# A change to a kernel

A Trainium2 kernel in raw Bass. Each change is traced through the code before it is run; then its result is given, and at the end why.

## The inputs

From the reference program:

~~~python
D_MODEL = 2048
BATCH = 1
SEQ = 512
DEPTH = 1
CHUNK = 64
WINDOW = 128
WINDOW_CHUNKS = WINDOW // CHUNK
ROPE_THETA = 10000.0
EPS = 1e-6
Q_BLOCK = 128
MASK_VALUE = -1e30
A_HEADS = 16
A_KV_HEADS = 2
A_HEAD_DIM = 64
A_WIDTH = A_HEADS * A_HEAD_DIM
B_HEADS = 8
B_Q_LORA = 512
B_KV_LORA = 256
B_NOPE = 128
B_ROPE = 64
B_V = 128
B_WIDTH = B_HEADS * B_V
MIX_WIDTH = A_WIDTH + B_WIDTH
A_Q_COLS = A_WIDTH
A_K_COLS = A_KV_HEADS * A_HEAD_DIM
A_V_COLS = A_KV_HEADS * A_HEAD_DIM
A_G_COLS = A_WIDTH
B_CQ_COLS = B_Q_LORA
B_CKV_COLS = B_KV_LORA
B_KR_COLS = B_ROPE
B_G_COLS = B_WIDTH
IN_COLS = A_Q_COLS + A_K_COLS + A_V_COLS + A_G_COLS + B_CQ_COLS + B_CKV_COLS + B_KR_COLS + B_G_COLS
kernel_name = "hybrid_swa_sink_mla_gated_block"
_drawn_inputs = setup_inputs
def setup_inputs(seed: int = 0) -> dict:
    key = jax.random.key(seed)
    ks = jax.random.split(key, 10)
    f32 = jnp.float32
    x = jax.random.normal(ks[0], (BATCH, SEQ, D_MODEL), f32)
    norm_in_w = 1.0 + 0.02 * jax.random.normal(ks[1], (D_MODEL,), f32)
    w_in = jax.random.normal(ks[2], (D_MODEL, IN_COLS), f32) * D_MODEL ** -0.5
    sinks_a = jax.random.normal(ks[3], (A_HEADS,), f32)
    q_a_norm_w = 1.0 + 0.02 * jax.random.normal(ks[4], (B_Q_LORA,), f32)
    w_q_b = jax.random.normal(ks[5], (B_Q_LORA, B_HEADS * (B_NOPE + B_ROPE)), f32) * B_Q_LORA ** -0.5
    kv_a_norm_w = 1.0 + 0.02 * jax.random.normal(ks[6], (B_KV_LORA,), f32)
    w_kv_b = jax.random.normal(ks[7], (B_KV_LORA, B_HEADS * (B_NOPE + B_V)), f32) * B_KV_LORA ** -0.5
    w_out = jax.random.normal(ks[8], (MIX_WIDTH, D_MODEL), f32) * MIX_WIDTH ** -0.5
    final_norm_w = 1.0 + 0.02 * jax.random.normal(ks[9], (D_MODEL,), f32)
    return {"x": x, "norm_in_w": norm_in_w, "w_in": w_in, "sinks_a": sinks_a,
            "q_a_norm_w": q_a_norm_w, "w_q_b": w_q_b, "kv_a_norm_w": kv_a_norm_w,
            "w_kv_b": w_kv_b, "w_out": w_out, "final_norm_w": final_norm_w}
def setup_inputs(seed=0):
    import zlib
    import numpy as np
    out = dict(_drawn_inputs(seed))
    spreads = {}
    factors = {'norm_in_w': 8.0,
     'sinks_a': 8.0,
     'q_a_norm_w': 8.0,
     'kv_a_norm_w': 8.0,
     'final_norm_w': 2.786}
    for name, (base, spread) in spreads.items():
        noise = np.random.default_rng([zlib.crc32(name.encode()), seed]).standard_normal(out[name].shape)
        drawn = base * np.exp(spread * noise) if base else spread * noise
        out[name] = __import__('jax').numpy.asarray(drawn.astype(out[name].dtype))
    for name, factor in factors.items():
        out[name] = (out[name] * factor).astype(out[name].dtype)
    return out
~~~

## The kernel

This version passes the check below. Parts that the changes do not touch are left out, as marked.

~~~python
from contextlib import ExitStack
import concourse.bass as bass
import numpy as np
from concourse import mybir
ALU = mybir.AluOpType
ACT = mybir.ActivationFunctionType
AX = mybir.AxisListType
F32 = mybir.dt.float32
F32R = mybir.dt.float32r
BF16 = mybir.dt.bfloat16
P = 128
D_MODEL, SEQ = 2048, 512
CHUNK = 64
EPS = 1e-6
MASK_VALUE = -1e30
A_HEADS, A_KV_HEADS, A_DIM = 16, 2, 64
B_HEADS, B_NOPE, B_ROPE, B_V = 8, 128, 64, 128
Q_LORA, KV_LORA = 512, 256
A_SCALE = A_DIM ** -0.5
B_SCALE = (B_NOPE + B_ROPE) ** -0.5
K_IN = D_MODEL // P
TOK = SEQ // P
A_TILES = A_HEADS * A_DIM // P
B_TILES = B_HEADS * B_V // P
MIX_TILES = A_TILES + B_TILES
CQ_T, CKV_T = Q_LORA // P, KV_LORA // P
CE = 1024
# ... lines 28 to 32 left out
PB0 = GT0 + 32
WO0 = PB0 + 12
CHUNKS = WO0 + 32
RAW, HL = 2, 4
AHEAD = 3
T_CQ, T_QA, T_KR, T_GT = 4, 8, 16, 17
T_PB = T_GT + 16
PAIRS = B_HEADS // 2
PB_TILES = 7
A_QUADS, A_CHUNKS = 4, SEQ // CHUNK
AT_SCORES = [{4: 0, 7: 1, 9: 2, 12: 3}] + [{2: 0, 5: 1, 8: 2, 11: 3}] * 3
AT_TRANSPOSE = [{7: 0, 9: 1, 12: 2, 14: 3}] + [{5: 0, 8: 1, 11: 2, 14: 3}] * 3
AT_PV = [{9: 0, 11: 1, 14: 2, 16: 3}] + [{7: 0, 10: 1, 13: 2, 16: 3}] * 3
Q_SPLIT_AT, GATED_AT, LATENT_AT = 13, 1, 11
B_STEPS = ("S0 F S1 L F S2 T0 F S3 T1 F S4 T2 F S5 F T3 S6 F V0 T4 S7 F T5 F T6 F T7 F").split()
T_BANK = (6, 6, 6, 6, 6, 6, 5, 6)
B_PIECES = [((0, (0, 1)),), ((1, (0, 1)),), ((2, (0, 1)),), ((3, (0, 1)),), ((4, (0, 1)),), ((4, (2, 3)),), ((5, (0, 1)),),
            ((5, (2, 3)),), ((6, (0, 1)),), ((6, (2, 3)),), ()]
CHUNK_OF_TILE = [(2, 2, 2, 2, 0, 1, 1)] + [(0, 0, 0, 0, 1, 2, 2)] * 3
TILE_ORDER = [(4, 5, 6, 0, 3, 1, 2)] + [(0, 1, 2, 3, 4, 5, 6)] * 3
TILE_POS = [{j: n for n, j in enumerate(order)} for order in TILE_ORDER]
SPLIT = [{j: n for n, j in enumerate(j for j in order if j != 4)} for order in TILE_ORDER]
B_SPLITS = {1: 0, 2: 1, 3: 2, 4: 3, 8: 5, 10: 6}
B_CHUNKS = {0: 0, 5: 1, 6: 2}
B_ROTARY = {6: 0, 7: 1}
M_AT = {1: 1, 2: 2, 4: 3, 5: 4, 7: 5, 9: 6}
OUT_PIECES = [2, 1, 1, 1, 1, 1, 2, 2, 2, 1, 2]
def build(nc, w_stream, x_t, x_nat, gains, final_w, tables, out):
    with ExitStack() as ctx:
        def sem(name):
            return ctx.enter_context(nc.semaphore(name))
        def bank(name):
            return ctx.enter_context(nc.psum_tensor(name, [P, 512], F32))
        base = (nc.sbuf_base + 31) // 32 * 32
        place = [base]
        def at(name, shape, dt, offset):
            return nc.alloc_sbuf_tensor_at(name, shape, dt, offset=offset)
        def region(nbytes):
            start = place[0]
            place[0] += (nbytes + 31) // 32 * 32
            return start
# ... lines 74 to 76 left out
        KB = 1024
# ... lines 78 to 83 left out
        mixed = at("mixed", [P, MIX_TILES, SEQ], F32, r_mixed)
# ... lines 85 to 104 left out
        gate_tmp = at("gate_tmp", [P, 2, SEQ], F32, r_rot)
        cos_b = [at("cos_b0", [P, SEQ], F32, r_x + 48 * KB), at("cos_b", [P, SEQ], F32, r_rot)]
        sin_b = [at("sin_b0", [P, SEQ], F32, r_x + 50 * KB), at("sin_b", [P, SEQ], F32, r_rot + 2048)]
# ... lines 108 to 117 left out
        t2 = at("t2", [P, SEQ], F32, r_tmp + 2048)
# ... lines 119 to 136 left out
        for par, r in enumerate((r_x, r4)):
# ... lines 138 to 148 left out
        B = [bank(f"bank{i}") for i in range(8)]
        def turned(w):
            u, n = w % 8, P * (w % 4 + 1)
            return B[T_BANK[u]][:, 0:n]
# ... lines 153 to 156 left out
        gains_landed, tables_landed, rot_landed = sem("gains_landed"), sem("tables_landed"), sem("rot_landed")
# ... lines 158 to 160 left out
        proj_done, proj_evac, gate_evac = sem("proj_done"), sem("proj_evac"), sem("gate_evac")
# ... lines 162 to 166 left out
        a_turned, a_pt_hi, a_pt_lo, a_pv, a_out = sem("a_turned"), sem("a_pt_hi"), sem("a_pt_lo"), sem("a_pv"), sem("a_out")
        gate_silu, gated = sem("gate_silu"), sem("gated")
        cqs_split, b_hi, b_lo = sem("cqs_split"), sem("b_hi"), sem("b_lo")
        b_rot_evac, b_rot, b_rot_hi, b_rot_lo = sem("b_rot_evac"), sem("b_rot"), sem("b_rot_hi"), sem("b_rot_lo")
        b_scores, b_max, b_exp, b_recip, b_probs = sem("b_scores"), sem("b_max"), sem("b_exp"), sem("b_recip"), sem("b_probs")
        b_turned, b_pt_hi, b_pt_lo, b_pv, b_out = sem("b_turned"), sem("b_pt_hi"), sem("b_pt_lo"), sem("b_pv"), sem("b_out")
# ... lines 173 to 198 left out
        def _(pool):
            def low_part(c, s):
                pool.wait_ge(w_hi_ready, c + 1)
                pool.tensor_tensor(w_lo[:, s % HL, :], w_raw[:, s % RAW, :], w_hi[:, s % HL, :].bitcast(F32), ALU.subtract)\
                    .then_inc(w_lo_ready, 1)
            def b_tile_low(p, j):
                n, par = 6 * p + SPLIT[p][j], p % 2
                pool.wait_ge(b_hi, n + 1)
                src = b_tmp[:, n % 2, :]
                if j in (1, 2):
                    dst, hi = vb_lo[par][:, 2 * j - 2:2 * j, :], vb_hi[par][:, 2 * j - 2:2 * j, :]
                    src = src.rearrange("p (a b) -> p a b", a=2)
                else:
                    dst, hi = (kn_lo, kn_hi) if j in (0, 3) else (qn_lo, qn_hi)
                    dst, hi = dst[par][:, j in (3, 6), :], hi[par][:, j in (3, 6), :]
                pool.tensor_tensor(dst, src, hi.bitcast(F32), ALU.subtract).then_inc(b_lo, 1)
            def mixed_low(j):
                pool.wait_ge(m_hi, j + 1)
                if j == 6:
                    pool.wait_ge(b_lo, 6 * PAIRS)
                pool.tensor_tensor(mx_lo[j][:, :, :], mixed[:, 2 * j:2 * j + 2, :], mx_hi[j][:, :, :].bitcast(F32), ALU.subtract)\
                    .then_inc(m_lo_pool, 1)
            b_head = PB0 + AHEAD + 3
            pool.wait_ge(w_lo_ready, 1)
            for c in range(1, HL):
                low_part(c, c)
            with pool.Fori(1, b_head // HL) as i:
                for s in range(HL):
                    low_part(HL * i + s, s)
            for c in range(b_head // HL * HL, b_head):
                low_part(c, c)
            for p in range(PAIRS):
                for f in range(len(B_PIECES)):
                    if p < PAIRS - 1:
                        if f in B_SPLITS:
                            b_tile_low(p + 1, B_SPLITS[f])
                        if f in B_CHUNKS:
# ... lines 236 to 250 left out
            with pool.Fori(0, 3) as n:
                for s in range(8):
                    low_part(8 * n + (head + s), head + s)
                    if s == 4:
                        pool.wait_ge(y_landed, 16 * 4)
                        for t in range(TOK):
                            pool.wait_ge(o_squared, 4 * n + (t + 2))
                            cols = bass.ds(SEQ * n, SEQ)
                            pool.tensor_tensor(y[:, t, cols], y[:, t, cols], fw[:, cols], ALU.mult).then_inc(o_gained, 1)
        @block.scalar
        def _(act):
            def high_part(c, s):
                act.wait_ge(w_landed[s % RAW], 8 * (c - s % RAW) + 16)
                if not isinstance(c, int) or c >= HL:
                    act.wait_ge(w_used, c - (HL - 1))
                act.activation(w_hi[:, s % HL, :], w_raw[:, s % RAW, :], ACT.Copy).then_inc(w_hi_ready, 1)
            def x_parts(j):
                act.wait_ge(x_landed[j % 2], 16 * (j // 2 + 1))
                for h in range(2):
                    k = 2 * j + h
                    ins = act.activation(x_hi[:, k, :], xs[:, j % 2, SEQ * h:SEQ * h + SEQ], ACT.Copy, scale=g_in[:, k:k + 1])
                ins.then_inc(x_hi_ready, 1)
                if j >= 3:
                    act.wait_ge(x_summed, j - 2)
                act.activation(acc[:, :] if j == 0 else sq[:, j % 2, :], xs[:, j % 2, :], ACT.Square).then_inc(x_squared, 1)
# ... lines 276 to 279 left out
            def preload(func):
                act.activation(preloaded[:, :], eps[:, :], func)
# ... lines 282 to 291 left out
            def root(n, total, width):
                act.wait_ge(norm_total, n)
                act.wait_ge(consts_set, 1)
                act.activation(t2[:, :], total, ACT.Sqrt, bias=eps[:, :], scale=1.0 / width).then_inc(norm_root, 1)
# ... lines 296 to 313 left out
            def a_split_k(t):
                act.wait_ge(a_scores, 4 * t)
                act.activation(ks_hi[:, CHUNK:], k_dup[:, t // 2, :], ACT.Copy).then_inc(a_kv_hi, 1)
            def a_split_v(t):
                act.wait_ge(a_pv, 4 * t + 1)
                g = t // 2
                act.activation(va[:, :, 0, :], v_f[:, :, 64 * g:64 * g + 64], ACT.Copy).then_inc(a_kv_hi, 1)
            def a_split_q(t):
                act.wait_ge(a_scores, 4 * t)
                for e in range(2):
                    h = slice(64 * e, 64 * e + 64)
                    act.activation(qs[h, :, :, e, :], mixed[h, 2 * t:2 * t + 2, :].rearrange("p m (c q) -> p m c q", q=CHUNK), ACT.Copy)\
                        .then_inc(a_q_hi, 1)
            def a_exps(t, u):
                slot = u % 2
                act.wait_ge(a_turned, A_QUADS * t + u + 1)
                act.wait_ge(a_shift, A_QUADS * t + u + 1)
                st = st_a[:, slot, :, :]
                for k in range(4):
                    act.activation(pa[:, slot, k, :], B[4 + slot][:, P * k:P * k + P], ACT.Exp,
                                   bias=st[:, 1, k:k + 1], scale=A_SCALE, accum_out=st[:, 3, k:k + 1])
                act.activation(st[:, 4, :], st[:, 2, :], ACT.Exp).then_inc(a_exp, 1)
            def a_pt_high(t, u):
                act.wait_ge(a_turned, A_QUADS * t + u + 3)
                act.wait_ge(a_pv, A_QUADS * t + u + 1)
                act.activation(pta_hi[:, :], B[6][:, :], ACT.Copy).then_inc(a_pt_hi, 1)
            def a_low_halves(t, i):
                act.wait_ge(a_pv, A_QUADS * t + i + 2)
                by_head = B[7][:, :].rearrange("p (c m e q) -> p e m c q", c=2, m=2, e=2)
                act.activation(o_low[0:64, :, :, :], by_head[64:128, 0], ACT.Copy)
                act.activation(o_low[64:128, :, :, :], by_head[0:64, 1], ACT.Copy).then_inc(a_low, 1)
# ... lines 345 to 350 left out
            for t in range(4):
                for hf in range(17):
# ... lines 353 to 368 left out
                    if hf == 12 and t == 3:
                        act.wait_ge(w_used, GT0 + 30)
                        act.dma_start(cos_b[0][:, :], tables[:, P:P + SEQ]).then_inc(rot_landed, 16)
                        act.dma_start(sin_b[0][:, :], tables[:, P + SEQ:P + 2 * SEQ]).then_inc(rot_landed, 16)
                if t == 1:
                    a_split_v(2)
                for ct in range(4):
                    act.wait_ge(gate_evac, 4 * t + (TOK + ct + 1))
                    dst = gate_tmp[:, ct, :] if ct < 2 else mixed[:, 2 * t + A_TILES + ct - 2, :]
                    act.activation(dst, dst, ACT.Silu).then_inc(gate_silu, 1)
            def b_rotary_high(p):
                par = p % 2
                act.wait_ge(b_rot, p + 1)
                act.activation(qr[par][0:64, 0, :], t3[0:64, :], ACT.Copy, scale=B_SCALE)
                act.activation(qr[par][64:128, 1, :], t3[64:128, :], ACT.Copy, scale=B_SCALE).then_inc(b_rot_hi, 1)
            def b_tile_high(p, j):
                idx, n = PB_TILES * p + TILE_POS[p][j], 6 * p + SPLIT[p][j]
                par, bk = p % 2, B[idx % 4]
                scale = B_SCALE if j >= 5 else 1.0
                act.wait_ge(proj_done, T_PB + idx + 1)
                if p > 0:
                    act.wait_ge(b_lo, n - 1)
                    act.activation(b_tmp[:, n % 2, :], bk[:, :], ACT.Copy, scale=scale)
                if j in (1, 2):
                    dst, src = vb_hi[par][:, 2 * j - 2:2 * j, :], bk[:, :].rearrange("p (a b) -> p a b", a=2)
                else:
                    dst, src = {0: kn_hi, 3: kn_hi, 5: qn_hi, 6: qn_hi}[j][par][:, {0: 0, 3: 1, 5: 0, 6: 1}[j], :], bk[:, :]
                act.activation(dst, src, ACT.Copy, scale=scale).then_inc(b_hi, 1)
            def b_expo(w):
                u = w % 8
                n = P * (u % 4 + 1)
                act.wait_ge(b_turned, w + 1)
                act.wait_ge(b_max, w + 1)
                act.activation(pb[:, u % 4, 0:n], B[4 + u % 2][:, 0:n], ACT.Exp, bias=st_b[:, u % 4, 0:1],
                               accum_out=st_b[:, u % 4, 2:3]).then_inc(b_exp, 1)
            def b_pt_high(w):
                i = w % 4
                act.wait_ge(b_turned, w + 5)
                if i == 0:
                    act.wait_ge(b_pv, w // 4 + 1)
                act.activation(ptb_hi[:, 0:i + 1, P * i:P * i + P], turned(w).rearrange("p (a b) -> p a b", a=i + 1),
                               ACT.Copy).then_inc(b_pt_hi, 1)
            def mixed_high(j):
                if j == 0:
                    act.wait_ge(lat_lo, 2 + CQ_T)
                elif j < 4 or j == 6:
                    act.wait_ge(b_pv, 7)
                elif j < 6:
                    act.wait_ge(proj_done, T_PB + PAIRS * PB_TILES)
                elif j == 7:
                    act.wait_ge(b_pv, 9)
                if j >= 4:
                    act.wait_ge(b_out, 2 * (j - 4) + 3)
                act.activation(mx_hi[j][:, :, :], mixed[:, 2 * j:2 * j + 2, :], ACT.Copy).then_inc(m_hi, 1)
            act.wait_ge(w_used, PB0)
            b_tile_high(0, 5)
            b_rotary_high(0)
# ... lines 426 to 428 left out
            for j in (0, 3):
                b_tile_high(0, j)
            preload(ACT.Exp)
            for j in (1, 2):
                b_tile_high(0, j)
            high_part(PB0 + AHEAD + 2, PB0 + AHEAD + 2)
            act.wait_ge(gated, 8)
            act.dma_start(cos_b[1][:, :], tables[:, P:P + SEQ]).then_inc(rot_landed, 16)
            act.dma_start(sin_b[1][:, :], tables[:, P + SEQ:P + 2 * SEQ]).then_inc(rot_landed, 16)
            for p in range(PAIRS):
                f = 0
                for step in B_STEPS:
                    w = 8 * p + (int(step[1]) if step[0] in "ST" else 0)
                    if step[0] == "S":
                        b_expo(w)
                    elif step[0] == "T":
                        b_pt_high(w)
                    elif step[0] == "F":
                        if p < PAIRS - 1:
                            if f == 8:
                                b_rotary_high(p + 1)
                            if f in B_SPLITS:
                                b_tile_high(p + 1, B_SPLITS[f])
                            if f in B_CHUNKS:
                                c = PB0 + 3 * (p + 1) + B_CHUNKS[f] + AHEAD
                                high_part(c, c)
# ... lines 455 to 471 left out
            def out_squares(n):
                for t in range(TOK):
                    act.wait_ge(o_evac, 4 * n + (t + 5))
                    act.wait_ge(o_squared, 4 * n + (t + 1))
                    act.activation(junk[:, :], y[:, t, bass.ds(SEQ * n, SEQ)], ACT.Square, accum_out=sumsq[:, t, bass.ds(n, 1)]).then_inc(o_squared, 1)
# ... lines 477 to 498 left out
        def _(dve):
# ... lines 500 to 537 left out
            def rotate_terms(src, cos, sin, count, evac=proj_evac):
                dve.tensor_tensor(t1[:, :], src[:, :], cos[:, :], ALU.mult)
                for q in range(4):
                    o = q ^ 1
                    ins = dve.tensor_tensor(t2[32 * q:32 * q + 32, :], src[32 * o:32 * o + 32, :], sin[32 * q:32 * q + 32, :], ALU.mult)
                ins.then_inc(evac, 1)
                dve.wait_ge(evac, count)
# ... lines 545 to 600 left out
            def a_maxima(t, u):
                slot, n = u % 2, A_QUADS * t + u
                st = st_a[:, slot, :, :]
                of_quad = bass.ds(4 * t, 4)
                dve.wait_ge(a_scores, n + 1)
                dve.reduce_max(st[:, 0, :], B[4 + slot][:, :].rearrange("p (a b) -> p a b", a=4), AX.X).then_inc(a_max, 1)
                dve.wait_ge(a_max, 2 * n + 1)
                dve.scalar_tensor_tensor(out=st[:, 1, :], in0=st[:, 0, :], scalar=-A_SCALE, op0=ALU.mult,
                                         in1=neg_sinks[:, of_quad], op1=ALU.min).then_inc(a_max, 1)
                dve.wait_ge(a_max, 2 * n + 2)
                dve.tensor_tensor(st[:, 2, :], st[:, 1, :], sinks[:, of_quad], ALU.add).then_inc(a_shift, 1)
            def a_normalise(t, u):
                slot, n = u % 2, A_QUADS * t + u
                st = st_a[:, slot, :, :]
                dve.wait_ge(a_exp, n + 3)
                dve.tensor_tensor(st[:, 5, :], st[:, 3, :], st[:, 4, :], ALU.add).then_inc(a_recip, 1)
                dve.wait_ge(a_recip, 2 * n + 1)
                dve.reciprocal(st[:, 5, :], st[:, 5, :]).then_inc(a_recip, 1)
                dve.wait_ge(a_recip, 2 * n + 2)
                dve.tensor_tensor(pa[:, slot, :, :], pa[:, slot, :, :], st[:, 5, :].unsqueeze(2).to_broadcast([P, 4, P]), ALU.mult)\
                    .then_inc(a_probs, 1)
            def a_pt_low(t, u):
                dve.wait_ge(a_pt_hi, A_QUADS * t + u + 1)
                dve.tensor_tensor(pta_lo[:, :], B[6][:, :], pta_hi[:, :].bitcast(F32), ALU.subtract).then_inc(a_pt_lo, 1)
            def a_take(t, i):
                dve.wait_ge(a_low, A_QUADS * t + i + 1)
                by_head = B[7][:, :].rearrange("p (c m e q) -> p e m c q", c=2, m=2, e=2)
                for e in range(2):
                    h = slice(64 * e, 64 * e + 64)
                    out_e = mixed[h, bass.ds(2 * t, 2), P * i:P * i + P].rearrange("p m (c q) -> p m c q", c=2)
                    ins = dve.tensor_tensor(out_e, by_head[h, e], o_low[h, :, :, :], ALU.add)
                ins.then_inc(a_out, 1)
            dve.wait_ge(rotated, 10)
            dve.tensor_copy(kr_hi[:, :], t3[:, :]).then_inc(lat_hi, 1)
            dve.wait_ge(lat_hi, 2)
            dve.tensor_tensor(kr_lo[:, :], t3[:, :], kr_hi[:, :].bitcast(F32), ALU.subtract).then_inc(lat_lo, 1)
            def a_split_k(t):
                dve.wait_ge(a_kv_hi, t + 1)
                dve.tensor_tensor(ks_lo[:, CHUNK:], k_dup[:, t // 2, :], ks_hi[:, CHUNK:].bitcast(F32), ALU.subtract).then_inc(a_kv_lo, 1)
            def a_split_v(t):
                dve.wait_ge(a_kv_hi, t + 2)
                g = t // 2
                dve.tensor_tensor(va[:, :, 1, :], v_f[:, :, 64 * g:64 * g + 64], va[:, :, 0, :].bitcast(F32), ALU.subtract)\
                    .then_inc(a_kv_lo, 1)
            def a_split_q(t):
                for e in range(2):
                    h, o = slice(64 * e, 64 * e + 64), slice(64 - 64 * e, 128 - 64 * e)
                    dve.wait_ge(a_q_hi, 2 * t + e + 1)
                    ins = dve.tensor_tensor(qs[o, :, :, e, :], mixed[h, 2 * t:2 * t + 2, :].rearrange("p m (c q) -> p m c q", q=CHUNK),
                                            qs[h, :, :, e, :].bitcast(F32), ALU.subtract)
                ins.then_inc(a_q_lo, 1)
            def gate(t):
                for ct in range(2):
                    dve.wait_ge(gate_silu, 4 * t + ct + 1)
                    dve.wait_ge(a_out, 4 * t + 5)
                    dve.tensor_tensor(mixed[:, 2 * t + ct, :], mixed[:, 2 * t + ct, :], gate_tmp[:, ct, :], ALU.mult).then_inc(gated, 1)
            a_split_k(0)
            a_split_q(0)
            for t in range(4):
                last = None
                for hf in range(17):
                    if hf == GATED_AT and t > 0:
                        gate(t - 1)
                    if last is not None and (hf in AT_TRANSPOSE[t] or hf - 2 in AT_SCORES[t] or hf in AT_SCORES[t]):
                        a_normalise(t, last)
                        last = None
                    if hf in AT_TRANSPOSE[t]:
                        a_pt_low(t, AT_TRANSPOSE[t][hf])
                    if hf in AT_PV[t] and hf < 16:
                        a_take(t, AT_PV[t][hf])
# ... lines 671 to 683 left out
                for ct in range(4):
                    dve.wait_ge(proj_done, 4 * t + (T_GT + ct + 1))
                    if ct < 2 and t > 0:
                        dve.wait_ge(gated, 2 * t)
                    dst = gate_tmp[:, ct, :] if ct < 2 else mixed[:, 2 * t + A_TILES + ct - 2, :]
                    dve.tensor_tensor(dst, B[ct][:, :], rstd[:, :], ALU.mult).then_inc(gate_evac, 1)
                    if ct == 1:
                        a_take(t, AT_PV[t][16])
            def b_rotary(p, part):
                if part == 0:
                    bk, own = B[(PB_TILES * p + TILE_POS[p][4]) % 4], min(p, 1)
                    dve.wait_ge(proj_done, T_PB + PB_TILES * p + TILE_POS[p][4] + 1)
                    dve.wait_ge(rot_landed, 32 * own + 32)
                    if p > 0:
                        dve.wait_ge(b_rot_lo, p)
                    dve.tensor_tensor(t1[:, :], bk[:, :], cos_b[own][:, :], ALU.mult)
                    for q in range(4):
                        o = q ^ 1
                        ins = dve.tensor_tensor(t2[32 * q:32 * q + 32, :], bk[32 * o:32 * o + 32, :], sin_b[own][32 * q:32 * q + 32, :], ALU.mult)
                    ins.then_inc(b_rot_evac, 1)
                else:
                    dve.wait_ge(b_rot_evac, p + 1)
                    dve.tensor_tensor(t3[:, :], t1[:, :], t2[:, :], ALU.add).then_inc(b_rot, 1)
            def b_tile_low(j):
                par, bk = 0, B[TILE_POS[0][j] % 4]
                dve.wait_ge(b_hi, SPLIT[0][j] + 1)
                if j >= 5:
                    hi, lo = qn_hi[0][:, j - 5, :], qn_lo[0][:, j - 5, :]
                    dve.scalar_tensor_tensor(out=lo, in0=bk[:, :], scalar=B_SCALE, op0=ALU.mult, in1=hi.bitcast(F32), op1=ALU.subtract)\
                        .then_inc(b_lo, 1)
                    return
                if j in (1, 2):
                    dst, hi, src = vb_lo[par][:, 2 * j - 2:2 * j, :], vb_hi[par][:, 2 * j - 2:2 * j, :], bk[:, :].rearrange("p (a b) -> p a b", a=2)
                else:
                    dst, hi, src = kn_lo[par][:, j // 3, :], kn_hi[par][:, j // 3, :], bk[:, :]
                dve.tensor_tensor(dst, src, hi.bitcast(F32), ALU.subtract).then_inc(b_lo, 1)
            def b_rotary_low(p):
                par = p % 2
                dve.wait_ge(b_rot_hi, p + 1)
                dve.scalar_tensor_tensor(out=qr[par][64:128, 0, :], in0=t3[0:64, :], scalar=B_SCALE, op0=ALU.mult,
                                         in1=qr[par][0:64, 0, :].bitcast(F32), op1=ALU.subtract)
                dve.scalar_tensor_tensor(out=qr[par][0:64, 1, :], in0=t3[64:128, :], scalar=B_SCALE, op0=ALU.mult,
                                         in1=qr[par][64:128, 1, :].bitcast(F32), op1=ALU.subtract).then_inc(b_rot_lo, 1)
            def b_maxima(w):
                u = w % 8
                n = P * (u % 4 + 1)
                dve.wait_ge(b_scores, w + 1)
                dve.reduce_max(st_b[:, u % 4, 0:1], B[4 + u % 2][:, 0:n], AX.X, negate=True).then_inc(b_max, 1)
            def b_normalise(w):
                u = w % 8
                n = P * (u % 4 + 1)
                dve.wait_ge(b_exp, w + 3)
                dve.reciprocal(st_b[:, u % 4, 3:4], st_b[:, u % 4, 2:3]).then_inc(b_recip, 1)
                dve.wait_ge(b_recip, w + 1)
                dve.tensor_scalar(pb[:, u % 4, 0:n], pb[:, u % 4, 0:n], st_b[:, u % 4, 3:4], None, ALU.mult).then_inc(b_probs, 1)
            def b_pt_low(w):
                i = w % 4
                dve.wait_ge(b_pt_hi, w + 1)
                dve.tensor_tensor(ptb_lo[:, 0:i + 1, P * i:P * i + P], turned(w).rearrange("p (a b) -> p a b", a=i + 1),
                                  ptb_hi[:, 0:i + 1, P * i:P * i + P].bitcast(F32), ALU.subtract).then_inc(b_pt_lo, 1)
            def b_take(head):
                dve.wait_ge(b_pv, head + 2)
                m = mixed[:, A_TILES + head, :]
                dve.tensor_tensor(m, B[7][:, :], m, ALU.mult).then_inc(b_out, 1)
            for part in range(2):
                b_rotary(0, part)
            b_tile_low(5)
            b_rotary_low(0)
            b_tile_low(6)
            gate(3)
            for j in (0, 3, 1, 2):
                b_tile_low(j)
            dve.wait_ge(gate_silu, 16)
            for p in range(PAIRS):
                f, late = 0, None
                for step in B_STEPS:
# ... lines 760 to 773 left out
                    elif step == "L":
                        if p > 0:
                            b_take(2 * p - 1)
                        continue
                    else:
                        if p < PAIRS - 1:
                            if f in B_ROTARY:
                                b_rotary(p + 1, B_ROTARY[f])
                            if f == 8:
                                b_rotary_low(p + 1)
                        if f == 9:
                            b_take(2 * p)
                        f += 1
                    if late is not None:
                        b_normalise(late)
                        late = None
            b_take(B_HEADS - 1)
            dve.wait_ge(m_hi, 8)
            dve.tensor_tensor(mx_lo[7][:, :, :], mixed[:, 14:16, :], mx_hi[7][:, :, :].bitcast(F32), ALU.subtract).then_inc(m_lo, 1)
            dve.wait_ge(y0_landed, 16)
            def residual(n, t):
                dve.wait_ge(o_done, 4 * n + (t + 1))
                ys = y[:, t, bass.ds(SEQ * n, SEQ)]
                dve.tensor_tensor(ys, B[t][:, :], ys, ALU.add).then_inc(o_evac, 1)
# ... lines 798 to 803 left out
            for t in range(TOK):
# ... lines 805 to 813 left out
                ys = y[:, t, 2 * SEQ:3 * SEQ]
                dve.tensor_scalar(ys, ys, fin[:, t, 2:3], None, ALU.mult).then_inc(o_scaled, 1)
        @block.tensor
        def _(pe):
            def three(dst, ah, al, bh, bl, start, stop, frees_chunk=False):
                ins = pe.matmul(dst, ah, bh, start=start, stop=False)
                if frees_chunk:
                    ins.then_inc(w_used, 1)
                pe.matmul(dst, al, bh, start=False, stop=False)
                return pe.matmul(dst, ah, bl, start=False, stop=stop)
            def columns(s, banks, tiles, ks, frees_chunk, width=SEQ):
                for ct in tiles:
                    for n, k in enumerate(ks):
                        o = width * n + P * ct
                        ins = three(B[banks[ct]][:, :], w_hi[:, s % HL, o:o + P], w_lo[:, s % HL, o:o + P],
                                    x_hi[:, k, :], x_lo[:, k, :], k == 0, k == K_IN - 1, frees_chunk and ct == tiles[0] and n == 0)
                    if ks[-1] == K_IN - 1:
                        ins.then_inc(proj_done, 1)
# ... lines 832 to 900 left out
            def a_transpose(t, u):
                slot = u % 2
                pe.wait_ge(a_probs, A_QUADS * t + u + 1)
                pe.wait_ge(a_pt_lo, A_QUADS * t + u + 1)
                for k in range(4):
                    ins = pe.transpose(B[6][:, P * k:P * k + P], pa[:, slot, k, :], ident[:, :])
                ins.then_inc(a_turned, 1)
            def a_product(t, i):
                pe.wait_ge(a_pt_lo, A_QUADS * t + i + 2)
                pe.wait_ge(a_out, A_QUADS * t + i + 1)
                if i == 0:
                    pe.wait_ge(a_kv_lo, t // 2 * 2 + 2)
                for c in range(2):
                    v, of_chunk = va[:, 2 * i + c, :, :].rearrange("p a b -> p (a b)"), slice(2 * P * c, 2 * P * c + 2 * P)
                    pe.matmul(B[7][:, of_chunk], v, pta_hi[:, of_chunk], start=c == 0, stop=False)
                    ins = pe.matmul(B[7][:, of_chunk], v, pta_lo[:, of_chunk], start=False, stop=c == 1)
                ins.then_inc(a_pv, 1)
# ... lines 918 to 937 left out
                a_product(t, AT_PV[t][16])
            def bank_free(idx):
                if idx < 4:
                    pe.wait_ge(gate_evac, 4 * 4 + idx + 1)
                    return
                p, pos = divmod(idx - 4, PB_TILES)
                j = TILE_ORDER[p][pos]
                if j == 4:
                    pe.wait_ge(b_rot_evac, p + 1)
                elif p == 0:
                    pe.wait_ge(b_lo, SPLIT[0][j] + 1)
                else:
                    pe.wait_ge(b_hi, 6 * p + SPLIT[p][j] + 1)
            def b_project(p, j, ks):
                idx = PB_TILES * p + TILE_POS[p][j]
                bk = B[idx % 4]
                c = PB0 + 3 * p + CHUNK_OF_TILE[p][j]
                slot = c % HL
                last = ks[-1] == (CKV_T if j < 4 else CQ_T) - 1
                if ks[0] == 0:
                    bank_free(idx)
                    pe.wait_ge(w_lo_ready, c + 1)
                if j in (1, 2):
                    for tt in range(2):
                        tok = 2 * (j - 1) + tt
                        for k in ks:
                            o = 512 + 256 * k
                            ins = three(bk[:, 256 * tt:256 * tt + 256], ckv_hi[:, k, P * tok:P * tok + P], ckv_lo[:, k, P * tok:P * tok + P],
                                        w_hi[:, slot, o:o + 256], w_lo[:, slot, o:o + 256], k == 0, k == CKV_T - 1)
                else:
                    rhs_hi, rhs_lo = (ckv_hi, ckv_lo) if j < 4 else (cqs_hi, cqs_lo)
                    step = P if j == 4 else 2 * P
                    for k in ks:
                        o = step * k + (P if j in (3, 6) else 0)
                        if p == 0 and j == 4:
                            pe.wait_ge(lat_lo, 3 + k)
                        ins = three(bk[:, :], w_hi[:, slot, o:o + P], w_lo[:, slot, o:o + P], rhs_hi[:, k, :], rhs_lo[:, k, :],
                                    k == 0, last and k == ks[-1], k == 0 and j in (0, 4, 5))
                if last:
                    ins.then_inc(proj_done, 1)
            def b_score(w):
                h, i, par = w % 8 // 4, w % 4, w // 8 % 2
                n = P * (i + 1)
                pe.wait_ge(b_exp, w + 1)
                if w % 8 == 1 and w > 1:
                    pe.wait_ge(b_pt_lo, w - 1)
                if i == 0:
                    pe.wait_ge(b_rot_lo, w // 8 + 1)
                    pe.wait_ge(b_lo, 3 + h if w < 8 else 6 * (w // 8) + 5 + h)
                dst = B[4 + w % 2][:, 0:n]
                q = slice(P * i, P * i + P)
                pe.matmul(dst, qr[par][:, h, q], kr_hi[:, 0:n], start=True, stop=False)
                pe.matmul(dst, qr[par][:, h, q], kr_lo[:, 0:n], start=False, stop=False)
                three(dst, qn_hi[par][:, h, q], qn_lo[par][:, h, q], kn_hi[par][:, h, 0:n], kn_lo[par][:, h, 0:n], False, False)
                pe.matmul(B[4 + w % 2][:, n - CHUNK:n], ident_bf[:, :], mask_bf[:, 1, 0, :], start=False, stop=True).then_inc(b_scores, 1)
            def b_transpose(w):
                pe.wait_ge(b_probs, w + 1)
                if w % 8 == 7:
                    pe.wait_ge(b_pt_lo, w)
                elif w % 8 == 6:
                    pe.wait_ge(b_exp, w + 4)
                else:
                    pe.wait_ge(b_pt_lo, w + 1)
                for kt in range(w % 4 + 1):
                    ins = pe.transpose(turned(w)[:, P * kt:P * kt + P], pb[:, w % 4, P * kt:P * kt + P], ident[:, :])
                ins.then_inc(b_turned, 1)
            def b_product(head):
                h, par = head % 2, head // 2 % 2
                pe.wait_ge(b_pt_lo, 4 * head + 5)
                pe.wait_ge(b_out, head + 1)
                if head == 0:
                    pe.wait_ge(a_out, 17)
                    pe.wait_ge(b_lo, 6)
                for kt in range(TOK):
                    v = slice(P * h, P * h + P)
                    ins = three(B[7][:, P * kt:SEQ], vb_hi[par][:, kt, v], vb_lo[par][:, kt, v],
                                ptb_hi[:, kt, P * kt:SEQ], ptb_lo[:, kt, P * kt:SEQ], kt == 0, kt == TOK - 1)
                ins.then_inc(b_pv, 1)
            def mixed_split(s):
                if s < 7:
                    pe.wait_ge(m_lo_pool, s + 1)
                else:
                    pe.wait_ge(m_lo, 1)
            def out_rows(n, s, t, frees_chunk):
                slot = (WO0 + s) % HL
                for kk in range(2):
                    ins = three(B[t][:, :], mx_hi[s][:, kk, P * t:P * t + P], mx_lo[s][:, kk, P * t:P * t + P],
                                w_hi[:, slot, SEQ * kk:SEQ * kk + SEQ], w_lo[:, slot, SEQ * kk:SEQ * kk + SEQ],
                                s == 0 and kk == 0, s == 7 and kk == 1, frees_chunk and kk == 0)
                if s == 7:
                    ins.then_inc(o_done, 1)
            for j in TILE_ORDER[0]:
                b_project(0, j, (0, 1) if j < 4 else (0, 1, 2, 3))
            for p in range(PAIRS):
                f = 0
                for step in B_STEPS:
                    if step[0] == "S":
                        b_score(8 * p + int(step[1]))
# ... lines 1036 to 1038 left out
                        b_product(2 * p)
                    elif step == "L":
                        if p > 0:
                            b_product(2 * p - 1)
                    else:
                        if p < PAIRS - 1:
                            if p == 0 and f == 0:
                                pe.wait_ge(b_lo, 6)
                            for j, ks in B_PIECES[f]:
                                b_project(p + 1, j, ks)
                        else:
                            done = sum(OUT_PIECES[:f])
                            for piece in range(done, done + OUT_PIECES[f]):
# ... lines 1052 to 1060 left out
            def out_chunks(n, chunks):
                for s in chunks:
                    pe.wait_ge(w_lo_ready, 8 * n + (WO0 + s + 1))
                    mixed_split(s)
                    for t in range(TOK):
                        if s == 0:
                            pe.wait_ge(o_evac, 4 * n + (t + 1))
                        out_rows(n, s, t, t == 0)
# ... lines 1069 to 1077 left out
def laid_out_weights(w_in, w_q_b, w_kv_b, w_out):
    def cols(*parts):
        return np.concatenate(parts, axis=1)
    def chunked(w, ks):
        k, c = w.shape
        return w.reshape(k // (P * ks), ks, P, c).transpose(0, 2, 1, 3).reshape(-1, P, ks * c)
# ... lines 1084 to 1086 left out
    stream = [chunked(cols(a_k, a_v, b_ckv), 2), chunked(b_cq, 2), chunked(a_q[:, 0:SEQ], 2), chunked(a_q[:, SEQ:], 2),
              chunked(cols(b_kr, b_kr), 8)]
# ... lines 1089 to 1094 left out
    for p in range(B_HEADS // 2):
        h = slice(2 * p, 2 * p + 2)
        kn = chunked(kv[:, h, :B_NOPE].reshape(KV_LORA, -1), 2)
        v = chunked(kv[:, h, B_NOPE:].reshape(KV_LORA, -1), 2)
        qn = chunked(q[:, h, :B_NOPE].reshape(Q_LORA, -1), 4)
        qr = chunked(q[:, h, B_NOPE:].reshape(Q_LORA, -1), 4)
        parts = [np.concatenate([kn, v], axis=2), np.concatenate([qr, pad], axis=2), qn]
        stream += parts[1:] + parts[:1] if p == 0 else parts
    for n in range(4):
        stream.append(chunked(w_out[:, SEQ * n:SEQ * n + SEQ], 2))
    stream = np.concatenate(stream, axis=0)
    assert stream.shape == (CHUNKS, P, CE)
    return np.ascontiguousarray(stream)
def rotary_tables():
    half = A_DIM // 2
    inv_freq = np.float32(1) / (np.float32(10000.0) ** (np.arange(0, A_DIM, 2, dtype=np.float32) / np.float32(A_DIM)))
    ang = np.arange(SEQ, dtype=np.float32)[None, :] * inv_freq.astype(np.float32)[:, None]
    cos, sin = np.cos(ang.astype(np.float64)), np.sin(ang.astype(np.float64))
    assert half == 32 and A_DIM == B_ROPE
    cos = np.concatenate([cos] * 4, axis=0)
    sin = np.concatenate([-sin, sin] * 2, axis=0)
    return np.ascontiguousarray(np.concatenate([np.eye(P), cos, sin], axis=1).astype(np.float32))
def kernel(x, norm_in_w, w_in, sinks_a, q_a_norm_w, w_q_b, kv_a_norm_w, w_kv_b, w_out, final_norm_w):
# ... lines 1118 to 1132 left out
    args = [nc.dram_tensor(name, a.shape, mybir.dt.from_np(a.dtype), kind="ExternalInput").ap() for name, a in arrays.items()]
    args.append(nc.dram_tensor("out", (1, SEQ, D_MODEL), F32, kind="ExternalOutput").ap())
# ... lines 1135 to 1138 left out
~~~

## The check

Each version is built for the chip and then run in the instruction-level simulator with its race detector on. The run must end, and the outputs must be finite and agree with the reference within bounds. A version can fail by a data race, a semaphore race, a deadlock, NaN or inf, wrong values, a read of memory that it has not written, or a refusal by the build. The simulator fills memory that was never written with NaN and refuses most reads of bytes that still belong to an earlier tile.

## Change 1, to the kernel above

~~~diff
--- before.py
+++ after.py
@@ -44,17 +44,18 @@
 AT_TRANSPOSE = [{7: 0, 9: 1, 12: 2, 14: 3}] + [{5: 0, 8: 1, 11: 2, 14: 3}] * 3
 AT_PV = [{9: 0, 11: 1, 14: 2, 16: 3}] + [{7: 0, 10: 1, 13: 2, 16: 3}] * 3
 Q_SPLIT_AT, GATED_AT, LATENT_AT = 13, 1, 11
-B_STEPS = ("S0 F S1 L F S2 T0 F S3 T1 F S4 T2 F S5 F T3 S6 F V0 T4 S7 F T5 F T6 F T7 F").split()
-T_BANK = (6, 6, 6, 6, 6, 6, 5, 6)
-B_PIECES = [((0, (0, 1)),), ((1, (0, 1)),), ((2, (0, 1)),), ((3, (0, 1)),), ((4, (0, 1)),), ((4, (2, 3)),), ((5, (0, 1)),),
-            ((5, (2, 3)),), ((6, (0, 1)),), ((6, (2, 3)),), ()]
-CHUNK_OF_TILE = [(2, 2, 2, 2, 0, 1, 1)] + [(0, 0, 0, 0, 1, 2, 2)] * 3
-TILE_ORDER = [(4, 5, 6, 0, 3, 1, 2)] + [(0, 1, 2, 3, 4, 5, 6)] * 3
-TILE_POS = [{j: n for n, j in enumerate(order)} for order in TILE_ORDER]
-SPLIT = [{j: n for n, j in enumerate(j for j in order if j != 4)} for order in TILE_ORDER]
-B_SPLITS = {1: 0, 2: 1, 3: 2, 4: 3, 8: 5, 10: 6}
-B_CHUNKS = {0: 0, 5: 1, 6: 2}
-B_ROTARY = {6: 0, 7: 1}
+B_STEPS = ("S0 F S1 L F S2 T0 F S3 T1 F S4 T2 F S5 T3 F S6 F V0 T4 S7 F T5 F T6 F T7 F").split()
+B_PIECES = [((4, (0, 1)),), ((4, (2, 3)),), ((5, (0, 1)),), ((5, (2, 3)),), ((6, (0, 1)),), ((6, (2, 3)),), ((0, (0, 1)),),
+            ((3, (0, 1)),), ((1, (0, 1)),), ((2, (0, 1)),), ()]
+CHUNK_OF_TILE = (2, 2, 2, 2, 0, 1, 1)
+TILE_ORDER = (4, 5, 6, 0, 3, 1, 2)
+TILE_POS = {j: n for n, j in enumerate(TILE_ORDER)}
+SPLIT = {j: n for n, j in enumerate(j for j in TILE_ORDER if j != 4)}
+B_SPLITS = {4: 5, 6: 6, 7: 0, 8: 3, 9: 1, 10: 2}
+B_CHUNKS = {1: 0, 3: 1, 6: 2}
+B_ROTARY = {2: (0,), 3: (1,), 4: (2,), 5: (3, 4), 6: (5,)}
+B_ROTARY_HIGH, B_ROTARY_LOW = 7, 8
+T_BANK = (6, 6, 7, 6, 6, 6, 5, 6)
 M_AT = {1: 1, 2: 2, 4: 3, 5: 4, 7: 5, 9: 6}
 OUT_PIECES = [2, 1, 1, 1, 1, 1, 2, 2, 2, 1, 2]
 def build(nc, w_stream, x_t, x_nat, gains, final_w, tables, out):
@@ -202,7 +203,7 @@
                 pool.tensor_tensor(w_lo[:, s % HL, :], w_raw[:, s % RAW, :], w_hi[:, s % HL, :].bitcast(F32), ALU.subtract)\
                     .then_inc(w_lo_ready, 1)
             def b_tile_low(p, j):
-                n, par = 6 * p + SPLIT[p][j], p % 2
+                n, par = 6 * p + SPLIT[j], p % 2
                 pool.wait_ge(b_hi, n + 1)
                 src = b_tmp[:, n % 2, :]
                 if j in (1, 2):
@@ -226,6 +227,11 @@
                 for s in range(HL):
                     low_part(HL * i + s, s)
             for c in range(b_head // HL * HL, b_head):
+                if c == b_head - 1:
+                    for ct in range(2):
+                        pool.wait_ge(gate_silu, 12 + ct + 1)
+                        pool.wait_ge(a_out, 12 + 5)
+                        pool.tensor_tensor(mixed[:, 6 + ct, :], mixed[:, 6 + ct, :], gate_tmp[:, ct, :], ALU.mult).then_inc(gated, 1)
                 low_part(c, c)
             for p in range(PAIRS):
                 for f in range(len(B_PIECES)):
@@ -382,7 +388,7 @@
                 act.activation(qr[par][0:64, 0, :], t3[0:64, :], ACT.Copy, scale=B_SCALE)
                 act.activation(qr[par][64:128, 1, :], t3[64:128, :], ACT.Copy, scale=B_SCALE).then_inc(b_rot_hi, 1)
             def b_tile_high(p, j):
-                idx, n = PB_TILES * p + TILE_POS[p][j], 6 * p + SPLIT[p][j]
+                idx, n = PB_TILES * p + TILE_POS[j], 6 * p + SPLIT[j]
                 par, bk = p % 2, B[idx % 4]
                 scale = B_SCALE if j >= 5 else 1.0
                 act.wait_ge(proj_done, T_PB + idx + 1)
@@ -432,9 +438,6 @@
             for j in (1, 2):
                 b_tile_high(0, j)
             high_part(PB0 + AHEAD + 2, PB0 + AHEAD + 2)
-            act.wait_ge(gated, 8)
-            act.dma_start(cos_b[1][:, :], tables[:, P:P + SEQ]).then_inc(rot_landed, 16)
-            act.dma_start(sin_b[1][:, :], tables[:, P + SEQ:P + 2 * SEQ]).then_inc(rot_landed, 16)
             for p in range(PAIRS):
                 f = 0
                 for step in B_STEPS:
@@ -444,8 +447,12 @@
                     elif step[0] == "T":
                         b_pt_high(w)
                     elif step[0] == "F":
+                        if p == 0 and f == 1:
+                            act.wait_ge(gated, 8)
+                            act.dma_start(cos_b[1][:, :], tables[:, P:P + SEQ]).then_inc(rot_landed, 16)
+                            act.dma_start(sin_b[1][:, :], tables[:, P + SEQ:P + 2 * SEQ]).then_inc(rot_landed, 16)
                         if p < PAIRS - 1:
-                            if f == 8:
+                            if f == B_ROTARY_HIGH:
                                 b_rotary_high(p + 1)
                             if f in B_SPLITS:
                                 b_tile_high(p + 1, B_SPLITS[f])
@@ -661,7 +668,8 @@
                 for hf in range(17):
                     if hf == GATED_AT and t > 0:
                         gate(t - 1)
-                    if last is not None and (hf in AT_TRANSPOSE[t] or hf - 2 in AT_SCORES[t] or hf in AT_SCORES[t]):
+                    before_split = hf == Q_SPLIT_AT and t < 3
+                    if last is not None and (before_split or hf in AT_TRANSPOSE[t] or hf - 2 in AT_SCORES[t] or hf in AT_SCORES[t]):
                         a_normalise(t, last)
                         last = None
                     if hf in AT_TRANSPOSE[t]:
@@ -690,23 +698,25 @@
                     if ct == 1:
                         a_take(t, AT_PV[t][16])
             def b_rotary(p, part):
+                bk, own = B[(PB_TILES * p + TILE_POS[4]) % 4], min(p, 1)
                 if part == 0:
-                    bk, own = B[(PB_TILES * p + TILE_POS[p][4]) % 4], min(p, 1)
-                    dve.wait_ge(proj_done, T_PB + PB_TILES * p + TILE_POS[p][4] + 1)
+                    dve.wait_ge(proj_done, T_PB + PB_TILES * p + TILE_POS[4] + 1)
                     dve.wait_ge(rot_landed, 32 * own + 32)
                     if p > 0:
                         dve.wait_ge(b_rot_lo, p)
                     dve.tensor_tensor(t1[:, :], bk[:, :], cos_b[own][:, :], ALU.mult)
-                    for q in range(4):
-                        o = q ^ 1
-                        ins = dve.tensor_tensor(t2[32 * q:32 * q + 32, :], bk[32 * o:32 * o + 32, :], sin_b[own][32 * q:32 * q + 32, :], ALU.mult)
-                    ins.then_inc(b_rot_evac, 1)
+                elif part <= 4:
+                    q = part - 1
+                    o = q ^ 1
+                    ins = dve.tensor_tensor(t2[32 * q:32 * q + 32, :], bk[32 * o:32 * o + 32, :], sin_b[own][32 * q:32 * q + 32, :], ALU.mult)
+                    if part == 4:
+                        ins.then_inc(b_rot_evac, 1)
                 else:
                     dve.wait_ge(b_rot_evac, p + 1)
                     dve.tensor_tensor(t3[:, :], t1[:, :], t2[:, :], ALU.add).then_inc(b_rot, 1)
             def b_tile_low(j):
-                par, bk = 0, B[TILE_POS[0][j] % 4]
-                dve.wait_ge(b_hi, SPLIT[0][j] + 1)
+                par, bk = 0, B[TILE_POS[j] % 4]
+                dve.wait_ge(b_hi, SPLIT[j] + 1)
                 if j >= 5:
                     hi, lo = qn_hi[0][:, j - 5, :], qn_lo[0][:, j - 5, :]
                     dve.scalar_tensor_tensor(out=lo, in0=bk[:, :], scalar=B_SCALE, op0=ALU.mult, in1=hi.bitcast(F32), op1=ALU.subtract)\
@@ -745,12 +755,11 @@
                 dve.wait_ge(b_pv, head + 2)
                 m = mixed[:, A_TILES + head, :]
                 dve.tensor_tensor(m, B[7][:, :], m, ALU.mult).then_inc(b_out, 1)
-            for part in range(2):
+            for part in range(6):
                 b_rotary(0, part)
             b_tile_low(5)
             b_rotary_low(0)
             b_tile_low(6)
-            gate(3)
             for j in (0, 3, 1, 2):
                 b_tile_low(j)
             dve.wait_ge(gate_silu, 16)
@@ -777,9 +786,9 @@
                         continue
                     else:
                         if p < PAIRS - 1:
-                            if f in B_ROTARY:
-                                b_rotary(p + 1, B_ROTARY[f])
-                            if f == 8:
+                            for part in B_ROTARY.get(f, ()):
+                                b_rotary(p + 1, part)
+                            if f == B_ROTARY_LOW:
                                 b_rotary_low(p + 1)
                         if f == 9:
                             b_take(2 * p)
@@ -941,17 +950,17 @@
                     pe.wait_ge(gate_evac, 4 * 4 + idx + 1)
                     return
                 p, pos = divmod(idx - 4, PB_TILES)
-                j = TILE_ORDER[p][pos]
+                j = TILE_ORDER[pos]
                 if j == 4:
                     pe.wait_ge(b_rot_evac, p + 1)
                 elif p == 0:
-                    pe.wait_ge(b_lo, SPLIT[0][j] + 1)
+                    pe.wait_ge(b_lo, SPLIT[j] + 1)
                 else:
-                    pe.wait_ge(b_hi, 6 * p + SPLIT[p][j] + 1)
+                    pe.wait_ge(b_hi, 6 * p + SPLIT[j] + 1)
             def b_project(p, j, ks):
-                idx = PB_TILES * p + TILE_POS[p][j]
+                idx = PB_TILES * p + TILE_POS[j]
                 bk = B[idx % 4]
-                c = PB0 + 3 * p + CHUNK_OF_TILE[p][j]
+                c = PB0 + 3 * p + CHUNK_OF_TILE[j]
                 slot = c % HL
                 last = ks[-1] == (CKV_T if j < 4 else CQ_T) - 1
                 if ks[0] == 0:
@@ -983,7 +992,7 @@
                     pe.wait_ge(b_pt_lo, w - 1)
                 if i == 0:
                     pe.wait_ge(b_rot_lo, w // 8 + 1)
-                    pe.wait_ge(b_lo, 3 + h if w < 8 else 6 * (w // 8) + 5 + h)
+                    pe.wait_ge(b_lo, 6 * (w // 8) + 3 + h)
                 dst = B[4 + w % 2][:, 0:n]
                 q = slice(P * i, P * i + P)
                 pe.matmul(dst, qr[par][:, h, q], kr_hi[:, 0:n], start=True, stop=False)
@@ -992,10 +1001,13 @@
                 pe.matmul(B[4 + w % 2][:, n - CHUNK:n], ident_bf[:, :], mask_bf[:, 1, 0, :], start=False, stop=True).then_inc(b_scores, 1)
             def b_transpose(w):
                 pe.wait_ge(b_probs, w + 1)
-                if w % 8 == 7:
+                if T_BANK[w % 8] == 5:
+                    pe.wait_ge(b_exp, w + 4)
+                elif T_BANK[w % 8] == 7:
+                    pe.wait_ge(b_out, w // 4 + 1)
+                    pe.wait_ge(a_out, 17)
+                elif w > 0 and T_BANK[(w - 1) % 8] != 6:
                     pe.wait_ge(b_pt_lo, w)
-                elif w % 8 == 6:
-                    pe.wait_ge(b_exp, w + 4)
                 else:
                     pe.wait_ge(b_pt_lo, w + 1)
                 for kt in range(w % 4 + 1):
@@ -1005,9 +1017,8 @@
                 h, par = head % 2, head // 2 % 2
                 pe.wait_ge(b_pt_lo, 4 * head + 5)
                 pe.wait_ge(b_out, head + 1)
-                if head == 0:
-                    pe.wait_ge(a_out, 17)
-                    pe.wait_ge(b_lo, 6)
+                if head % 2 == 0:
+                    pe.wait_ge(b_lo, 6 * (head // 2) + 6)
                 for kt in range(TOK):
                     v = slice(P * h, P * h + P)
                     ins = three(B[7][:, P * kt:SEQ], vb_hi[par][:, kt, v], vb_lo[par][:, kt, v],
@@ -1026,7 +1037,7 @@
                                 s == 0 and kk == 0, s == 7 and kk == 1, frees_chunk and kk == 0)
                 if s == 7:
                     ins.then_inc(o_done, 1)
-            for j in TILE_ORDER[0]:
+            for j in TILE_ORDER:
                 b_project(0, j, (0, 1) if j < 4 else (0, 1, 2, 3))
             for p in range(PAIRS):
                 f = 0
@@ -1042,7 +1053,7 @@
                             b_product(2 * p - 1)
                     else:
                         if p < PAIRS - 1:
-                            if p == 0 and f == 0:
+                            if p == 0 and f == 2:
                                 pe.wait_ge(b_lo, 6)
                             for j, ks in B_PIECES[f]:
                                 b_project(p + 1, j, ks)
@@ -1099,7 +1110,7 @@
         qn = chunked(q[:, h, :B_NOPE].reshape(Q_LORA, -1), 4)
         qr = chunked(q[:, h, B_NOPE:].reshape(Q_LORA, -1), 4)
         parts = [np.concatenate([kn, v], axis=2), np.concatenate([qr, pad], axis=2), qn]
-        stream += parts[1:] + parts[:1] if p == 0 else parts
+        stream += parts[1:] + parts[:1]
     for n in range(4):
         stream.append(chunked(w_out[:, SEQ * n:SEQ * n + SEQ], 2))
     stream = np.concatenate(stream, axis=0)
~~~

### Trace

1. The hunks in order.
 - Constants: `B_STEPS` moves T3 ahead of the sixth F. `T_BANK[2]` becomes 7. Pieces, tile order, chunks, splits and rotary parts take one order for all pairs.
 - Pool `b_tile_low`: index only.
 - Pool low-part tail: two gate products over `mixed` and `gate_tmp`, with `gated`.
 - ACT: index only in `b_tile_high`; the `cos_b[1]`/`sin_b[1]` loads and `wait_ge(gated, 8)` move to p 0, f 1; the rotary high moves to f 7.
 - DVE: `before_split` normalise; `b_rotary` in six parts; `gate(3)` removed; rotary low at f 8.
 - PE: `bank_free`, `b_project`, and the waits of `b_score`, `b_transpose` and `b_product`; `b_lo` 6 now waited at f 2.
 - Host: chunk order is q-rope, qn, kv for every pair.

2. Tile order and split order. `TILE_ORDER` 4,5,6,0,3,1,2 gives `SPLIT` 5→0, 6→1, 0→2, 3→3, 1→4, 2→5. `B_SPLITS` visits 5,6,0,3,1,2 at f = 4,6,7,8,9,10, so the n values 6p..6p+5 rise on ACT and on Pool. The pieces finish tile 5 at f 3, tile 6 at f 5, tile 0 at f 6, tile 3 at f 7, tile 1 at f 8 and tile 2 at f 9. Each high part comes one or more F later.

3. Banks 0..3 in the first trip, pair 1. Tile 4 has idx 7 (bank 3), and `bank_free(7)` looks up pos 3, j 0, so it waits `b_lo` 4. Tile 5 is idx 8: pos 4, j 3, `b_lo` 5. Tile 6 is idx 9, `b_lo` 6. Tile 3 is idx 11: idx 7 was j 4, so it waits `b_rot_evac` 2, given by part 4 at f 5 while PE needs it at f 7. Tile 1 is idx 12 and waits `b_hi` 7, tile 5's high part at f 4. All are ordered.

4. Does the later `b_lo` 6 wait let Pool increment `b_lo` among DVE's six? Pool's n = 6 needs `b_hi` 7, which needs `proj_done` of tile 5. PE issues that only after `pe.wait_ge(b_lo, 6)` at f 2. Pieces 0 and 1 are tile 4, which touches no `b_hi`. Closed by the moved wait.

5. Bank 7 as a transpose target, w = 8p+2. PE waits `b_out` ≥ w//4+1 = 2p+1. `b_product(head)` waiting `b_out` head+1 shows that `b_take(head)` brings it to head+2, so 2p+1 means take(2p-1) is complete. For p = 0, `a_out` 17 covers the last `a_take`. The next writer, `b_product(2p)`, waits `b_pt_lo` 8p+5, i.e. w = 8p+3 read, which is after w = 8p+2 in DVE order. Width 384 fits 512. No collision.

6. Other transposes. w%8 = 3 waits `b_pt_lo` w, meaning w-2 was read, the last bank 6 user. w%8 = 7 does the same after u 6 in bank 5. u = 6 waits `b_exp` w+4, the exp of S7. u = 4 and 0 wait w+1. These counts agree with `b_pt_low(w)` giving w+2.

7. Operand readiness. `b_score` waits 6·pair+3+h: kn for head 0 is split 2, for head 1 split 3, with the qn tiles earlier. `b_product` waits 6·pair+6, all of v. Both match the new order for p = 0, 1 and 3. Host chunks (rope, qn, kv) match `CHUNK_OF_TILE` (2,2,2,2,0,1,1).

8. Rotary. `t1` for p+1 is written at f 2 after `b_rot_lo` p+1. Part 4 increments `b_rot_evac`, and part 5 waits it before reading `t1`/`t2`. The DVE queue completes in order, so the last increment covers parts 0..3. ACT's f 7 and DVE's f 8 chain through `b_rot` and `b_rot_hi`. Closed.

9. The moved gate. `gate(t-1)` on DVE runs for t = 1, 2, 3, giving `gated` = 6. The last two increments now exist only in the Pool code under `if c == b_head - 1:` inside `for c in range(b_head // HL * HL, b_head)`. Does c reach `b_head - 1` in that loop? It does only if `b_head` is not a multiple of 4, since `range(HL·q, b_head)` is empty otherwise. The `Fori` before it handles the rest and has no gate.

10. Value of `b_head`. It is PB0 + AHEAD + 3 = PB0 + 6, and PB0 = GT0 + 32. GT0's definition is in omitted lines, but the printed stream gives the chunks before the gates. The first piece is 128+128+256 = 512 columns by 2048 rows with ks 2, so 2048/256 = 8 chunks. `b_cq` is 8, the two `a_q` halves 8 each, and `b_kr` twice is 128 columns with ks 8, so 2048/1024 = 2. The sum is 34. The gates are 2048×2048 values over 128·1024 = 32 chunks, agreeing with GT0+32. Pairs take 3 each (12) and w_out 4·8 = 32, agreeing with WO0 and CHUNKS. So GT0 = 34, PB0 = 66, b_head = 72.

11. Run by hand: Pool does c = 1, 2, 3; `Fori(1, 18)` covers c = 4..71; the tail is `range(72, 72)`, with no trip. The Python `if` is never evaluated, and no Pool gate instruction is emitted. In the earlier version that empty loop was harmless, because 71 was already done in the `Fori`.

12. Consequence. ACT at p = 0, f = 1 executes `act.wait_ge(gated, 8)` with `gated` at 6. No printed instruction can raise it. ACT stops before the `cos_b[1]` loads and before `b_expo(2)`; `b_exp` stays at its value after w = 1, so DVE's `b_normalise(2)` never passes. PE's T2 waits `b_probs` 3 for ever. Pool reaches `low_part(72)` and waits for its high part. Every engine stalls.

13. Was another fault met earlier? `before_split` only makes the pending normalise earlier, using `a_exp` of a quad already issued; `last = None` prevents a repeat. The removed DVE `gate(3)` leaves `dve.wait_ge(gate_silu, 16)` in place. No race was found before f 1 of pair 0. The omitted DVE step lines are not guessed at.

14. Weighing: the orderings in steps 2 to 8 close. Step 11 is certain on every schedule given GT0 = 34, which the chunk arithmetic fixes apart from an unseen padding chunk. The forecast is that ACT hangs on `gated`.

Verdict before the run: it deadlocks (chance of passing: 8 in 100).

### Result

The version deadlocked.

~~~text
DeadlockException: Deadlock detected!
simulate(): machine quiescent with 36 timeline(s) still parked — deadlock:
  core 0 I-2130: parked on SemWait { wait: SyncWait { sync_type: semaphore, id: 159, ant_name: Some("b_exp"), wait_mode: sem_ge_imm, wait_value: Some(5), wait_reg: None }, receive_overhead_ns: 7 }
  core 0 I-253: parked on SemWait { wait: SyncWait { sync_type: semaphore, id: 102, ant_name: Some("w_hi_ready"), wait_mode: sem_ge_imm, wait_value: Some(73), wait_reg: None }, receive_overhead_ns: 35 }
[cut]
~~~

## Trying a fix

Steps 9 to 12 found it. `b_exp` 5 is the count DVE's `b_normalise(2)` waits for, and `w_hi_ready` 73 is Pool's `low_part(72)`. Both sit behind ACT's `gated` 8. The message is cut. Splitting at `b_head - 1` makes the tail run.

~~~diff
--- before.py
+++ after.py
@@ -224,8 +224,8 @@
             for c in range(1, HL):
                 low_part(c, c)
-            with pool.Fori(1, b_head // HL) as i:
+            with pool.Fori(1, (b_head - 1) // HL) as i:
                 for s in range(HL):
                     low_part(HL * i + s, s)
-            for c in range(b_head // HL * HL, b_head):
+            for c in range((b_head - 1) // HL * HL, b_head):
                 if c == b_head - 1:
                     for ct in range(2):
~~~

The loop now covers chunks 4 to 67 and the tail 68 to 71, so both products run before `low_part(71)` and `gated` reaches 8. Their waits, `gate_silu` 14 and `a_out` 17, do not depend on the low part of chunk 71. Every chunk is still split once, in order. The risk left is a second fault in the reordered pair loop or in left-out lines. Chance of passing: 80 in 100.

The patched version passed the check.

The pass confirms that the tail now runs and the two products reach `gated` 8, and it shows no second fault; the version was not run on a chip. The patch cures the fault and gives up no part of the change, since the products still precede `low_part(71)`. The first sentence of the try takes step 12 whole, but PE stops at T1, not T2. That `b_exp` 5 is `b_normalise(2)` rests on left-out DVE lines and is only likely.

## Why change 1 failed

The deciding rule comes from the code: a wait passes only if emitted instructions supply its count, and a Python `if` in a loop with no trips emits none. Before the change, `gate(3)` on DVE stood outside any such loop and supplied the last two increments. A chip would hang as well, since the Trainium skill's page on debugging hangs names unsatisfiable semaphore waits as a cause; not run.

The trace in hindsight. Steps 9 to 11 decided it and hold. Step 3 is false in "waits `b_lo` 4", "`b_lo` 5" and "`b_lo` 6": `SPLIT[j] + 1` for j 0, 3, 1 is 3, 4, 5. Step 12 is false in "PE's T2 waits `b_probs` 3 for ever": PE does not reach T2. T1 comes first and waits `b_pt_lo` 2, which `b_pt_low(0)` gives only after ACT's `b_pt_high(0)`, and that comes after f 1 on ACT. Step 10 inferred the unprinted GT0, step 14 allowed for unseen padding, and the pass of the patched version agrees with `b_head` 72. Step 13 left the omitted DVE step lines unread.

To carry over. When work is moved under an `if` on a loop's last index, compute the remainder loop's bounds with the real constants: a tail that is empty emits nothing, and a wait elsewhere may count on its increments.
